# A change to a kernel

A Trainium2 kernel in Tile. Each change is traced through the code before it is run; then its result is given, and at the end why.

## The inputs

From the reference program:

~~~python
D_MODEL = 1024
BATCH = 1
SEQ = 512
DEPTH = 1
ATTN_HEADS = 8
ATTN_HEAD_DIM = 64
ATTN_WIDTH = ATTN_HEADS * ATTN_HEAD_DIM
DILATED_PATTERNS = ((128, 1), (512, 4), (2048, 16))
ATTN_BLOCK = 128
N_BUCKETS = 32
MAX_DISTANCE = 2048
NEG_INF = -1e30
HGRN_HEADS = 8
HGRN_KEY_DIM = 128
HGRN_VAL_DIM = 128
HGRN_FDIM = HGRN_HEADS * HGRN_KEY_DIM
HGRN_WIDTH = HGRN_HEADS * HGRN_VAL_DIM
HGRN_CHUNK = 64
IN_WIDTH = 4 * ATTN_WIDTH + 2 * HGRN_FDIM + 2 * HGRN_WIDTH + 2 * D_MODEL
EPS = 1e-6
PLE_DIM = 256
N_HEADS_MLA = 8
QK_NOPE_DIM = 64
QK_ROPE_DIM = 32
QK_HEAD_DIM = QK_NOPE_DIM + QK_ROPE_DIM
V_HEAD_DIM = 64
Q_LORA_RANK = 768
KV_LORA_RANK = 256
MLA_WIDTH = N_HEADS_MLA * V_HEAD_DIM
ROPE_BASE = 10000.0
Q_BLOCK = 128
HYENA_WIDTH = 512
FILTER_EMB_DIM = 33
FILTER_ORDER = 64
DECAY_TARGET = 1e-2
FAST_DECAY_PCT = 0.3
SLOW_DECAY_PCT = 1.5
MIX_WIDTH = MLA_WIDTH + HYENA_WIDTH
IN_PROJ_WIDTH = Q_LORA_RANK + KV_LORA_RANK + QK_ROPE_DIM + 3 * HYENA_WIDTH
D_FF = 2816
def setup_inputs(seed=0):
    out = dict(first_inputs(seed))
    for name, value in second_inputs(seed + 1).items():
        if name != "x":
            out[name + "_2"] = value
    for name, value in third_inputs(seed + 2).items():
        if name != "x":
            out[name + "_3"] = value
    return out
def setup_inputs(seed=0):
    import zlib
    import numpy as np
    out = dict(_drawn_inputs(seed))
    spreads = {}
    factors = {}
    for name, (base, spread) in spreads.items():
        noise = np.random.default_rng([zlib.crc32(name.encode()), seed]).standard_normal(out[name].shape)
        drawn = base * np.exp(spread * noise) if base else spread * noise
        out[name] = __import__('jax').numpy.asarray(drawn.astype(out[name].dtype))
    for name, factor in factors.items():
        out[name] = (out[name] * factor).astype(out[name].dtype)
    return out
~~~

## The kernel

This version passes the check below. Parts that the changes do not touch are left out, as marked.

~~~python
import math
from contextlib import ExitStack
import numpy as np
import concourse.bass as bass
import concourse.tile as tile
from concourse import mybir
from concourse.masks import make_identity
F32 = mybir.dt.float32
F32R = mybir.dt.float32r
I32 = mybir.dt.int32
AF = mybir.ActivationFunctionType
ALU = mybir.AluOpType
# ... lines 13 to 19 left out
def tiles_T(w, ksplit):
# ... lines 21 to 23 left out
    for nk in ksplit:
        out.append(np.ascontiguousarray(a[:, :, k0 : k0 + nk]).reshape(N // P, P, nk * P))
# ... lines 26 to 38 left out
class K:
# ... lines 40 to 47 left out
        self.pp = ctx.enter_context(tc.tile_pool(name="ps", bufs=1, space=PSUM))
# ... lines 49 to 63 left out
    def v(self, key, i=0, n=1, rows=P):
        o = self.vecmap[key]
        return self.vec[0:rows, o + i : o + i + n]
# ... lines 67 to 69 left out
        r = self.wp.tile([P, 1024], F32, tag="wraw", bufs=self.WRAW, name=self.name("wr"))
# ... lines 71 to 77 left out
        hi = self.wp.tile([P, 1024], F32R, tag="whi", bufs=self.WHL, name=self.name("wh"))
# ... lines 79 to 84 left out
    def acc_T(self, ps, w, act, nk, start=True, stop=True, m=P, n=T, k0=0):
# ... lines 86 to 93 left out
        ps = self.bank(tag, bufs)
# ... lines 95 to 128 left out
    def split_scaled(self, pr, src, g, p=P):
        nc = self.nc
        hi, l = pr
        nc.scalar.activation(out=hi[:p], in_=src, func=AF.Copy, scale=g)
        nc.vector.scalar_tensor_tensor(
            out=l[:p], in0=src, scalar=g, in1=hi[:p].bitcast(F32), op0=ALU.mult, op1=ALU.subtract
        )
        return pr
# ... lines 137 to 148 left out
        ps = self.bank(tag, bufs)
# ... lines 150 to 169 left out
        ps = self.bank("t", 2)
# ... lines 171 to 181 left out
    def __init__(self, k, pool, bufs=1):
# ... lines 183 to 193 left out
        ps = k.bank("t", 2)
# ... lines 195 to 200 left out
        ps = k.bank("t", 2)
# ... lines 202 to 204 left out
class Norm:
# ... lines 206 to 208 left out
    def add(self, x):
        i = len(self.pairs)
        self.pairs.append(self.k.split_scaled(self.mk(i), x, self.g(i)))
# ... lines 212 to 230 left out
def consts1():
# ... lines 232 to 241 left out
    for H in LV:
        m = (s // (2 * H) == t // (2 * H)) & (s % (2 * H) < H) & (t % (2 * H) >= H)
        ms.append(m.reshape(P, 64 // H, 2, H)[:, :, 1].reshape(P, 64))
    ms.append(s == t)
# ... lines 246 to 285 left out
        ps = k.bank("t", 2)
# ... lines 287 to 296 left out
    def __init__(self, k, pool, part, bufs=4, direct=()):
        self.k, self.part, self.pool, self.bufs, self.direct = k, part, pool, bufs, direct
        self.n, self.r, self.acc, self.ps = 0, {}, None, None
# ... lines 300 to 326 left out
        ps = self.bank()
# ... lines 328 to 335 left out
def start(k, early):
    nc = k.nc
    with k.tc.tile_pool(name="b1s", bufs=1) as pool:
# ... lines 339 to 343 left out
        for i in range(NK):
            x = pool.tile([P, T], F32, tag=f"x{i}", name=f"x{i}")
            nc.sync.dma_start(out=x, in_=k.aps["xT"][i])
            xs.append(x)
# ... lines 348 to 388 left out
        for i in range(NK):
# ... lines 390 to 394 left out
            h.append((hi, lo))
    return h, tab
def attn1(k, h, tab, oa, op):
    nc = k.nc
    with k.tc.tile_pool(name="a1", bufs=1) as p:
        vt = {}
        gate = Ada(k, p, 2, 2)
        def proj(pr):
# ... lines 403 to 409 left out
            for hh in range(2):
# ... lines 411 to 414 left out
                kp.append(kt)
# ... lines 416 to 430 left out
        def scores(pr, q, kp):
            res = []
            for hh in range(2):
# ... lines 434 to 466 left out
                res.append((pt, off))
            return res
        def values(pr, pts, v, z2):
# ... lines 470 to 480 left out
                    e = p.tile([P, T], F32, tag="pT", bufs=3, name=k.name("pT"))
# ... lines 482 to 486 left out
            f = p.tile([P, T], F32, tag="of", bufs=2, name=k.name("of"))
            nc.vector.scalar_tensor_tensor(out=f, in0=po, scalar=0.5, in1=z2, op0=ALU.mult, op1=ALU.mult)
            oa.append(k.split(k.pair(op, f"oa{pr}"), f))
# ... lines 490 to 497 left out
def hgrn(k, h, ob, op):
    nc = k.nc
    with k.tc.tile_pool(name="hg", bufs=1) as p:
# ... lines 501 to 619 left out
        def values(hd, AD, Q, S, v, z2):
# ... lines 621 to 638 left out
            f = p.tile([P, T], F32, tag="of", bufs=2, name=k.name("of"))
            nc.vector.scalar_tensor_tensor(out=f, in0=ps, scalar=k.hog, in1=z2, op0=ALU.mult, op1=ALU.mult)
            ob.append(k.split(k.pair(op, f"ob{hd}"), f, lo="g"))
# ... lines 642 to 653 left out
def block1_end(k, h, oa, ob, gate, xp, done):
    nc = k.nc
    xs = []
    for i in range(NK):
        x = xp.tile([P, T], F32, tag=f"x{i}", name=k.name("x"))
        nc.scalar.dma_start(out=x, in_=k.aps["xT"][i])
        xs.append(x)
    with k.tc.tile_pool(name="b1e", bufs=1) as p:
        y = []
        for n in range(NK):
            sg = []
            for nm in ("ga", "gb"):
# ... lines 666 to 669 left out
                sg.append(s)
# ... lines 671 to 677 left out
            y.append(k.split(k.pair(p, f"y{n}"), f))
# ... lines 679 to 727 left out
def prep2(i):
# ... lines 729 to 755 left out
    vec = [
# ... lines 757 to 763 left out
        ("ona", cols(i["out_norm_attn_2"][0])),
        ("onh", cols(i["out_norm_hyena_2"][0])),
# ... lines 766 to 773 left out
    for j in range(3):
        vec.append((f"scw{j}", cols(i["short_conv_w_2"][0][j])))
        vec.append((f"fcw{j}", cols(i["ffn_conv_w_2"][0][j])))
# ... lines 777 to 787 left out
class Early2:
# ... lines 789 to 800 left out
    def load0(self, p):
# ... lines 802 to 811 left out
        for i in range(NT):
            self.dec.append(self.p.tile([P, T], F32, tag="dec", bufs=4, name=k.name("dec")))
            nc.sync.dma_start(out=self.dec[i], in_=k.aps["c_dec"][i])
        self.pa = [k.split(k.pair(p, f"pa{i}"), pt[:, i], lo="g") for i in range(2)]
    def load_fw(self, f):
        self.cw.append(self.k.raw(self.k.aps["c_fw"][f]))
# ... lines 818 to 820 left out
        ps = k.bank("s", 2)
# ... lines 822 to 832 left out
    def emb(self, ns):
        k, p, nc = self.k, self.p, self.k.nc
        for n in ns:
# ... lines 836 to 841 left out
            self.e.append(e)
# ... lines 843 to 853 left out
    def filt(self, t):
        k, p, nc = self.k, self.p, self.k.nc
        fb = []
        for j in range(2):
# ... lines 858 to 862 left out
            fb.append(f)
        if t == 0:
            nc.gpsimd.memset(fb[1][0:1, :], 0.0)
        for op, l, nm in ((ALU.add, self.sm, "sm"), (ALU.subtract, self.df, "df")):
# ... lines 867 to 869 left out
            l.append(k.split(k.pair(p, f"{nm}{t}"), s, lo="v" if add else "g"))
# ... lines 871 to 887 left out
class TwoNorms:
# ... lines 889 to 893 left out
    def add(self, x):
        k, i = self.k, len(self.pairs)
        self.pairs.append(k.split_scaled(k.A(i), x, self.gg[:, i : i + 1]))
# ... lines 897 to 916 left out
def load_x(k, pool, src):
    xs = []
    for i in range(NK):
        x = pool.tile([P, T], F32, tag=f"x{i}", name=k.name("x"))
        k.nc.scalar.dma_start(out=x, in_=src[i])
        xs.append(x)
    return xs
def mix2(k, h, r12, bc, kf, xp, x1, done):
    nc = k.nc
    V, G, S = nc.vector, nc.gpsimd, nc.scalar
    with k.tc.tile_pool(name="m2", bufs=1) as p:
# ... lines 928 to 938 left out
        for j in range(2):
# ... lines 940 to 945 left out
            tabs.append(tb)
        def tmp(bufs=8, n=T, tag="tmp"):
# ... lines 948 to 959 left out
        with k.tc.tile_pool(name="m2a", bufs=1) as pa:
            def latent(nm, n, g):
                out, acc = [], None
                for i in range(n):
                    ps = k.proj_T([k.aps[nm][i]], h)
                    out.append(k.split_scaled(k.pair(pa, f"{nm}{i}"), ps, k.v(g, i)))
# ... lines 966 to 1032 left out
            return k.rsqrt(ss, 8, 1.0 / 96)
        def head_scale(x, w, pe, t, r):
            V.tensor_tensor(
                out=x[:, t, :, :w], in0=x[:, t, :, :w], in1=r[:, :, None].to_broadcast([P, 8, w]), op=ALU.mult
            )
            if pe is not None:
                V.tensor_tensor(
                    out=x[:, t, :, 64:96], in0=pe[:, t : t + 1, :].to_broadcast([P, 8, 32]),
                    in1=r[:, :, None].to_broadcast([P, 8, 32]), op=ALU.mult,
                )
        bp = k.ctx2.enter_context(k.tc.tile_pool(name="m2b", bufs=1))
        B = lambda i: k.pair(bp, f"B{i}")
        with k.tc.tile_pool(name="m2d", bufs=1) as pd:
            norms = [(kt, 64, kpr, t) for t in range(NT)] + [(qh, 96, None, t) for t in range(NT)]
            def turned(i, u):
                ps = k.bank("t", 2)
                for t in range(NT):
                    nc.tensor.transpose(ps[:, t * P : (t + 1) * P], u[:, t * P : (t + 1) * P], k.ident)
                for t in range(NT):
                    if i == 0:
                        un[t] = B(t)
                    s = slice(i * P, (i + 1) * P)
                    S.copy(out=un[t][0][:, s], in_=ps[:, t * P : (t + 1) * P])
                    V.tensor_tensor(
                        out=un[t][1][:, s], in0=ps[:, t * P : (t + 1) * P], in1=un[t][0][:, s].bitcast(F32), op=ALU.subtract
                    )
            us, fs = [], []
            for i in range(4):
                a = uh(8 + i)
                fs += [head_sums(*norms[2 * i]), head_sums(*norms[2 * i + 1])]
                b = uh(4 + i)
                u = tmp()
                V.tensor_tensor(out=u, in0=a, in1=b, op=ALU.mult)
                S.dma_start(out=su[i], in_=u)
                us.append(u)
                if i:
                    turned(i - 1, us[i - 1])
                for j in (2 * i, 2 * i + 1):
                    head_scale(*norms[j], fs[j])
            rotate(qh[:, :, :, 64:80], qh[:, :, :, 80:96], tabs[0], 8)
            def gate0(i):
                t = uh(i)
                S.dma_start(out=sx0[i], in_=t)
            gate0(0)
            Y = [None] * 8
            def forward(f):
                hi, lo = k.w(k.aps["c_fw"][f])
                ab, kk = [], []
                for j in range(2):
                    ps = k.bank()
                    k.acc_T(ps, (hi[:, j * 512 :], lo[:, j * 512 :]), un, NT)
                    ab.append(ps)
                    t = tmp()
                    S.dma_start(out=t, in_=kf[j, f])
                    kk.append(t)
                m = [tmp() for j in range(2)]
                V.tensor_tensor(out=m[0], in0=ab[0], in1=kk[0], op=ALU.mult)
                V.tensor_tensor(out=m[1], in0=ab[1], in1=kk[1], op=ALU.mult)
                G.tensor_tensor(out=m[0], in0=m[0], in1=m[1], op=ALU.subtract)
                V.tensor_tensor(out=kk[1], in0=ab[0], in1=kk[1], op=ALU.mult)
                V.tensor_tensor(out=kk[0], in0=ab[1], in1=kk[0], op=ALU.mult)
                G.tensor_tensor(out=kk[0], in0=kk[0], in1=kk[1], op=ALU.add)
                Y[f] = k.split(k.A(f), m[0])
                Y[4 + f] = k.split(k.A(4 + f), kk[0])
            ym = []
            hacc = [None]
            def inverse(half):
                ps = [k.bank(), k.bank()]
                for f in range(8):
                    wi = k.w(k.aps["c_inv"][f], 512)
                    for j in range(2):
                        c = 2 * half + j
                        a, b = (y[:, c * P : (c + 1) * P] for y in Y[f])
                        k.mm(ps[j], a, wi[0][:, :T], f == 0, False)
                        k.mm(ps[j], a, wi[1][:, :T], False, False)
                        k.mm(ps[j], b, wi[0][:, :T], False, f == 7)
                for j in range(2):
                    c = 2 * half + j
                    u, x0 = tmp(), tmp()
                    S.dma_start(out=u, in_=su[c])
                    S.dma_start(out=x0, in_=sx0[c])
                    V.scalar_tensor_tensor(out=u, in0=u, scalar=k.v("hbias", c), in1=ps[j], op0=ALU.mult, op1=ALU.add)
                    G.tensor_tensor(out=u, in0=u, in1=x0, op=ALU.mult)
                    ym.append(k.split_scaled(B(4 + c), u, k.v("onh", c)))
                    hacc[0] = k.sq_add(hacc[0], c, u)
            gs = pd.tile([P, 1], F32, tag="gs", name="gs")
            V.tensor_scalar(out=gs, in0=k.v("gq"), scalar1=96**-0.5, scalar2=None, op0=ALU.mult)
            def heads(hd):
                res = []
                for x, g, nm in ((qh, gs, "qT"), (kt, k.v("gk"), "kT")):
                    ps = k.bank("t", 2)
                    for t in range(NT):
                        nc.tensor.transpose(ps[0:96, t * P : (t + 1) * P], x[:, t, hd], k.ident)
                    hi = pd.tile([P, T], F32R, tag=nm + "h", bufs=2, name=k.name(nm))
                    lo = pd.tile([P, T], F32R, tag=nm + "l", bufs=2, name=k.name(nm))
                    res.append(k.split_scaled((hi, lo), ps[0:96], g[0:96], p=96))
                return res
            def scores(hd, qT, kT, den):
                pt = []
                st = pd.tile([P, NT], F32, tag="st", bufs=2, name=k.name("st"))
                for i in range(NT):
                    ps = k.bank("s", 2)
                    s = slice(i * P, (i + 1) * P)
                    k.mm(ps, qT[0][0:96, s], kT[0][0:96], True, False)
                    k.mm(ps, qT[0][0:96, s], kT[1][0:96], False, False)
                    k.mm(ps, qT[1][0:96, s], kT[0][0:96], False, True)
                    V.tensor_reduce(out=st[:, i : i + 1], in_=ps, op=ALU.max, axis=mybir.AxisListType.X, negate=True)
                    e = pd.tile([P, T], F32, tag="P", bufs=4, name=k.name("P"))
                    S.activation(out=e, in_=ps, func=AF.Exp, bias=st[:, i : i + 1], accum_out=den[:, i, hd % 2 : hd % 2 + 1])
                    pt.append(e)
                return pt
            ya = []
            aacc = [None]
            def values(hd, pt, po, rows):
                hh = hd % 2
                for j in range(NT):
                    ps = k.bank("t", 2)
                    for i in range(NT):
                        nc.tensor.transpose(ps[:, i * P : (i + 1) * P], pt[i][:, j * P : (j + 1) * P], k.ident)
                    e = pd.tile([P, T], F32, tag="pT", bufs=2, name=k.name("pT"))
                    if j % 2:
                        V.tensor_copy(out=e, in_=ps)
                    else:
                        S.copy(out=e, in_=ps)
                    k.mm(po[hh * 64 : hh * 64 + 64], v[:, j, hd], e, j == 0, j == NT - 1)
                if hh:
                    i = hd // 2
                    y = tmp(1, T, "ya")
                    V.tensor_tensor(out=y, in0=po, in1=rows, op=ALU.mult)
                    ya.append(k.split_scaled(B(i), y, k.v("ona", i)))
                    aacc[0] = k.sq_add(aacc[0], i, y, tag="sg")
            def inverse_sums(den):
                V.reciprocal(out=den, in_=den)
                return spread(den, tmp(1, T, "rows"))
            fill = [
                lambda: (gate0(1), turned(3, us[3])),
                lambda: forward(0),
                lambda: forward(1),
                lambda: (gate0(2), forward(2)),
                lambda: forward(3),
                lambda: (gate0(3), inverse(0)),
                lambda: inverse(1),
            ]
            qk = heads(0)
            spread = HeadRows(k, pd)
            rows = None
            for hd in range(8):
                if hd % 2 == 0:
# ... lines 1181 to 1193 stand in the diff
            for n in range(NK):
                ps = k.proj_T([k.aps[nm][n]], act, nks=(4,))
                if bcn is None:
                    bcn = k.rows(k.rsqrt(k.col_sums(acc), NT, 1.0 / 512))
                t = tmp()
                k.times(t, ps, bcn)
                G.tensor_tensor(out=xs[n], in0=xs[n], in1=t, op=ALU.add)
                if last:
                    done(xs[n])
        k.ctx2.close()
    return xs
def silu2(k, pool, out, x, tag="th", bufs=2):
    nc = k.nc
    th = pool.tile([P, T], F32, tag=tag, bufs=bufs, name=k.name(tag))
    nc.scalar.activation(out=th, in_=x, func=AF.Tanh, scale=0.5)
    nc.vector.scalar_tensor_tensor(out=out, in0=th, scalar=1.0, in1=x, op0=ALU.add, op1=ALU.mult)
def ffn2(k, h, bc, xs, done):
    nc = k.nc
    with k.tc.tile_pool(name="f2", bufs=1) as p:
        tile = lambda tag: p.tile([P, T], F32, tag=tag, bufs=2, name=k.name(tag))
        for half in range(2):
            act = []
            for j in range(11 * half, 11 * half + 11):
                ps = k.proj_T([k.aps["w2upg"][j]], h)
                pu = k.proj_T([k.aps["w2upu"][j]], h)
                g = conv3(k, tile("us"), tile("cg"), ps, bc, "fcw", "fcb", j)
                u = conv3(k, tile("us"), tile("cu"), pu, bc, "fcw", "fcb", 22 + j)
                s = p.tile([P, T], F32, tag="sl", bufs=2, name=k.name("sl"))
                silu2(k, p, s, g)
                nc.vector.scalar_tensor_tensor(out=s, in0=s, scalar=0.5, in1=u, op0=ALU.mult, op1=ALU.mult)
                act.append(k.split(k.pair(p, f"a{j % 11}"), s, lo="g"))
            down(k, [k.aps[f"w2dn{2 * half + i}"] for i in range(2)], act, xs, done if half else None)
def down(k, ws, act, xs, done):
    for n in range(NK):
        ps = k.proj_T([w[n] for w in ws], act, nks=(6, 5))
        k.nc.vector.tensor_tensor(out=xs[n], in0=xs[n], in1=ps, op=ALU.add)
        if done:
            done(xs[n])
def ple(k, xs, xa, early, done):
    nc = k.nc
    with k.tc.tile_pool(name="pl", bufs=1) as p:
        bc = k.rows(early.re)
        hg = p.tile([P, NK], F32, tag="hg", name="hg")
        nc.vector.tensor_scalar(out=hg, in0=k.v("ple_norm", 0, 8), scalar1=0.5, scalar2=None, op0=ALU.mult)
        for n in range(NK):
            e = p.tile([P, T], F32, tag="e", bufs=3, name=k.name("e"))
            nc.scalar.dma_start(out=e, in_=early.ed[n])
            nc.gpsimd.tensor_tensor(out=e, in0=e, in1=bc, op=ALU.mult)
            ps = k.proj_T([k.aps["w2pg"][n]], xa)
            s = p.tile([P, T], F32, tag="sg", bufs=2, name=k.name("sg"))
            nc.scalar.activation(out=s, in_=ps, func=AF.Tanh, scale=0.5)
            nc.vector.scalar_tensor_tensor(out=s, in0=s, scalar=1.0, in1=e, op0=ALU.add, op1=ALU.mult)
            nc.vector.scalar_tensor_tensor(
                out=xs[n], in0=s, scalar=hg[:, n : n + 1], in1=xs[n], op0=ALU.mult, op1=ALU.add
            )
            done(xs[n])
OFF = {(0, 1): 0, (0, 2): 128, (0, 3): 256, (1, 2): 384, (1, 3): 512, (2, 3): 640}
def consts3():
    f32 = np.float32
    s, t = np.arange(P)[:, None], np.arange(P)[None]
    tri = (s <= t).astype(f32)
    mneg = np.where(s <= t, 0.0, -1e30).astype(f32)
    lg = np.log1p(-np.exp2(-5.0 - np.arange(4, dtype=f32))).astype(f32)
    p, u = np.arange(P)[:, None], np.arange(T)[None]
    G = np.where(u >= p, np.exp(lg[:, None, None].astype(np.float64) * (u - p)), 0.0) * 128**-0.5
    invf = (f32(10000.0) ** (-np.arange(0, 128, 2, dtype=f32) / f32(128))).astype(f32)
    sgn = np.where(np.arange(P) < 64, -1.0, 1.0).astype(f32)
    sel = (np.arange(P)[:, None] % 32 == np.arange(12)[None]).astype(f32)
    return {
        "c_tri": tri,
        "c_mneg": mneg,
        "c_G": G.astype(f32),
        "c_rot": np.stack([np.concatenate([invf, invf]), sgn], 1).astype(f32),
        "c_sel": sel,
    }
def prep3(i):
    w = i["w_in_3"][0]
    o = np.cumsum([0, 1536, 768, 768, 12, 768, 1280, 12, 512, 512, 512, 512])
    seg = lambda j: w[:, o[j] : o[j + 1]]
    a = {}
# ... lines 1274 to 1302 left out
    for j in range(4):
        vec.append((f"mcw{j}", cols(i["ml_conv_w_3"][0][j])))
        vec.append((f"ccw{j}", cols(i["ssd_conv_w_3"][0][j])))
# ... lines 1306 to 1422 left out
        ps = k.bank("o", 1)
# ... lines 1424 to 1441 left out
        ps = k.bank(tag, bufs)
# ... lines 1443 to 1446 left out
    for c, ps in prod:
# ... lines 1448 to 1481 left out
        ps = k.proj_T([k.aps["w3o"][hd]], self.h)
# ... lines 1483 to 1522 left out
        ps = k.bank("t", 2)
# ... lines 1524 to 1526 left out
class Ssd:
# ... lines 1528 to 1538 left out
        ps = k.proj_T([k.aps["w3xbc"][i]], self.h)
# ... lines 1540 to 1542 left out
    def group(self, gi):
        k, p = self.k, self.p
        bt = self.xbc(6 + gi, p.tile([P, T], F32, tag="B", bufs=1, name=k.name("B")))
        ct = self.xbc(8 + gi, p.tile([P, T], F32, tag="C", bufs=1, name=k.name("C")))
        for c, ps in causal_T(k, bt, ct):
# ... lines 1548 to 1552 left out
        ps = k.bank("t", 2)
# ... lines 1554 to 1563 left out
        ps = k.proj_T([k.aps["w3z"][pr]], self.h)
# ... lines 1565 to 1646 left out
        ps = k.proj_T([k.aps["w3rg"][hd]], self.h)
# ... lines 1648 to 1658 left out
        for c, ps in causal_T(k, self.kk[hd], self.q[hd]):
# ... lines 1660 to 1687 left out
        ps = k.bank("t", 2)
# ... lines 1689 to 1693 left out
def mix3(k, h, norm, mix):
    nc = k.nc
    with k.tc.tile_pool(name="b3", bufs=1) as sh:
# ... lines 1697 to 1704 left out
        with k.tc.tile_pool(name="ml", bufs=1) as mp:
# ... lines 1706 to 1708 left out
            with k.tc.tile_pool(name="sd", bufs=1) as sp:
# ... lines 1710 to 1714 left out
                fill = [
# ... lines 1716 to 1721 left out
                for hd in range(12):
                    if hd % 2 == 0:
                        po, z = k.bank("o", 1), zn
                    fill.pop(0)()
# ... lines 1726 to 1732 left out
            with k.tc.tile_pool(name="rt", bufs=1) as rp:
                t = Retention(k, h, r, bc, mix, rp, sh)
                fill = [
# ... lines 1736 to 1738 left out
                for hd in range(6):
                    A = m.head(hd)
                    fill.pop(0)()
# ... lines 1742 to 1752 left out
def ffn3(k, h, norm, xs, mk, done):
    nc = k.nc
    with k.tc.tile_pool(name="f3", bufs=1) as p:
        for half in range(2):
            act = []
            for j in range(11 * half, 11 * half + 11):
# ... lines 1759 to 1766 left out
                act.append(k.split(mk(p, j % 11), s, lo="g"))
            down(k, [k.aps[f"w3dn{2 * half + i}"] for i in range(2)], act, xs, done if half else None)
def build(tc, aps, out, vecmap):
    with ExitStack() as ctx:
# ... lines 1771 to 1773 left out
        def xpool():
            c = ExitStack()
            stack.append(c)
            return c.enter_context(tc.tile_pool(name=k.name("x"), bufs=1, side="right"))
        def drop():
            stack.pop().close()
# ... lines 1780 to 1788 left out
        ffn2(k, h, nf2, xs, lambda x: xa.append(k.split(k.A(len(xa)), x)))
        with tc.tile_pool(name="B", bufs=1) as bp:
            B = lambda i: k.pair(bp, f"B{i}")
            n3 = Norm(k, lambda i: k.v("norm_mix_3", i), B)
# ... lines 1793 to 1800 left out
            nf3 = Norm(k, lambda i: k.v("norm_ffn_3", i), B)
# ... lines 1802 to 1812 left out
            ffn3(
                k, h, nf3, xs, lambda p, j: k.A(j) if j < 8 else k.pair(p, f"a{j}"),
                lambda x: acc.append(k.sq_add(acc[-1] if acc else None, len(acc), x)),
# ... lines 1816 to 1823 left out
def kernel(**inputs):
# ... lines 1825 to 1834 left out
    vecs.append(("sel2", (np.arange(P)[:, None] % 32 == np.arange(2)[None]).astype(np.float32)))
# ... lines 1836 to 1849 left out
~~~

## The check

Each version is built for the chip and then run in the instruction-level simulator with its race detector on. The run must end, and the outputs must be finite and agree with the reference within bounds. A version can fail by a data race, a semaphore race, a deadlock, NaN or inf, wrong values, a read of memory that it has not written, or a refusal by the build. The simulator fills memory that was never written with NaN and refuses most reads of bytes that still belong to an earlier tile. Tile gives a tile its slot at its first write; tiles of one tag take their slots in the order in which the code first writes them, while other ready work may be reordered; a deadlock over slots is found when the kernel is built.

## Change 1, to the kernel above

~~~diff
--- before.py
+++ after.py
@@ -1181,13 +1181,13 @@
                     po = k.bank("o", 1)
                     den = pd.tile([P, NT, 2], F32, tag="den", bufs=2, name=k.name("den"))
                 pt = scores(hd, *qk, den)
-                if fill:
-                    fill.pop(0)()
                 if hd < 7:
                     qk = heads(hd + 1)
                 if hd % 2:
                     rows = inverse_sums(den)
                 values(hd, pt, po, rows)
+            for f in fill:
+                f()
         xs = load_x(k, xp(), x1)
         for act, nm, acc, last in ((ym, "w2outh", hacc[0], False), (ya, "w2outa", aacc[0], True)):
             bcn = None
~~~

### Trace

1. There is one hunk, in the `for hd in range(8)` loop of `mix2`. (a) It removes `if fill: fill.pop(0)()`, which ran one entry between `scores` and `heads(hd + 1)` on hd 0 to 6. (b) It adds `for f in fill: f()` after the loop. The moved work is `turned(3, us[3])`, `gate0(1..3)`, `forward(0..3)` and `inverse(0..1)`. It touches PSUM tag "t" (2), the default `k.bank()`, ring "tmp" (8), DRAM `sx0`, and the pairs `un` = B0..B3, A0..A7 and B4..B7. No shape or operand changes.

2. Count and names: `fill` has seven entries and the list is iterated once, so all seven run in the old relative order. `ym` and `hacc[0]` are filled by `inverse` before the tuple `((ym, "w2outh", hacc[0], False), ...)` is evaluated, because the new loop stands above it. The values exist. This closes.

3. DRAM order: `S.dma_start(out=sx0[i], in_=t)` for i=1..3 still comes before `S.dma_start(out=x0, in_=sx0[c])` in `inverse`, with the same relative order inside `fill`. `su[3]` is written before the loop. The hunk leaves those pairs as they were relative to one another.

4. Who holds B0..B3? In `turned`, `if i == 0: un[t] = B(t)` with `B = lambda i: k.pair(bp, f"B{i}")` from pool "m2b" of `bufs=1`. Slices 0, 1 and 2 are written before the loop, through `turned(i - 1, us[i - 1])` for i=1..3. Slice 3 is written by `turned(3, us[3])`, and the readers are `k.acc_T(ps, ..., un, NT)` in `forward(0..3)`. So the first tiles of tags B0..B3 are released only after `forward(3)`.

5. Who else takes these tags? `values` at odd hd has `ya.append(k.split_scaled(B(i), y, k.v("ona", i)))` with i = hd//2. At hd=1 this is a second tile of tag B0. Its first write must wait until the first B0 is released, which is after `forward(3)`. The question is whether `forward(3)` can be moved ahead of the stalled loop work.

6. The old order, by hand. hd=0 runs `turned(3)` before `values(0)`; hd=1, 2, 3 run `forward(0..2)`; hd=4 runs `forward(3)` after `scores(4)` and before `values(4)`. The second B0 write stalls at hd=1, but `scores(4)` needs only "P" slots freed by the transposes in `values(3)`. Those need a `po` for hd 2/3, whose bank is freed by `V.tensor_tensor(out=y, in0=po, in1=rows, ...)` at hd=1, and that multiply does not need B0. So `forward(3)` is reachable, and the stalled split resumes afterwards.

7. The new order. hd=0: `values(0)` runs. hd=1: `y = tmp(1, T, "ya")` takes the sole "ya" slot and po(0/1) is consumed. The split into the new B0 stalls, so y(0) stays live. hd=2: `k.bank("o", 1)` is free and `values(2)` runs. hd=3: the matmuls end, but y(1) wants the one "ya" slot, still held by y(0). The multiply reading po(2/3) therefore cannot run, and the "o" bank stays held.

8. hd=4: po(4/5) needs the "o" bank. In `values(4)`, `k.mm(po[...], v[:, j, hd], e, j == 0, ...)` cannot run. The "pT" tiles have `bufs=2`, so j=0 and j=1 fill them. For j=2 the transposes fill a "t" bank that cannot be copied out, for j=3 a second one. Both "t" banks are then held; any earlier transposes of `heads(5)` precede these and do not help.

9. Can `turned(3)` go around? It opens with `ps = k.bank("t", 2)`, the same tag. First writes of one tag follow code order, and `turned(3)` is now written after every "t" tile of `heads` and `values` through hd=7. Its transposes have no slot before those of `values(4)` are released. `forward(0)` reads slice 3 of every `un[t]` by `acc_T` over NT, so it waits for `turned(3)`, and `forward(3)` does likewise.

10. The ring closes: first B0 release ← `forward(3)` ← `turned(3)` ← "t" banks of `values(4)` ← "pT" ← po(4/5) in the single "o" bank ← y(1) multiply ← "ya" slot of y(0) ← split into the second B0 ← first B0 release. No independent work breaks an edge, and reordering across tags does not help. The bodies of `pair` and `bank` are left out; the printed calls give `bufs=1` for the pool, and 2 and 1 for the banks.

11. Could it instead be a stale read, `forward` reading the new B0? The second B0 is not first written until the old one is released, so the overwrite never occurs. The Trainium skill does not say that tiles of one tag take their slots in code order.

12. Remaining places: `us[3]` lives longer in the "tmp" ring of 8; "ya" and "rows" have their own tags, so no loop line printed adds to that ring. No new operand or engine appears.

13. Ranking: the slot cycle of step 10 holds on every schedule and is met while the kernel is built, before any value is computed. The forecast is a deadlock.

Verdict before the run: it deadlocks (chance of passing: 4 in 100).

### Result

The version deadlocked.

~~~text
DeadlockException: Deadlock detected!
Tile wh1698_8180 (needed by I-8182, InstTensorCopy from kernel.py::80) is waiting for a slot of tag 'whi' of pool 'w' (bufs=3); all of that tag's slots are held by wh1666_8038, wh1679_8090, wh1693_8143.
Tile wr1734_8334 (needed by I-8335, InstDMACopy from kernel.py::71) is waiting for a slot of tag 'wraw' of pool 'w' (bufs=4); all of that tag's slots are held by wr1697_8178, wr1710_8230, wr1724_8283, wr1731_8322.
Tile B01496_7454 (needed by I-7456, InstActivation from kernel.py::132) is waiting for a slot of tag 'B0h' of pool 'm2b' (bufs=1); all of that tag's slots are held by B01374_6964.
Tile ya1550_7632 (needed by I-7633, InstTensorTensor from kernel.py::1161) is waiting for a slot of tag 'ya' of pool 'm2' (bufs=1); all of that tag's slots are held by ya1495_7452.
Tile o1554_7641 (needed by I-7697, InstMatmult from kernel.py::84) is waiting for a slot of tag 'o' of pool 'ps' (bufs=1); all of that tag's slots are held by o1499_7460.
Tile pT1576_7711 (needed by I-7712, InstTensorCopy from kernel.py::1156) is waiting for a slot of tag 'pT' of pool 'm2d' (bufs=2); all of that tag's slots are held by pT1572_7695, pT1574_7703.
Tile t1588_7751 (needed by I-7752, InstMatmult from kernel.py::1125) is waiting for a slot of tag 't' of pool 'ps' (bufs=2); all of that tag's slots are held by t1575_7706, t1577_7714.
If the tiles on a line above must be live at the same time, raise bufs= for their tag or give some of them another tag.
  line 1846, in kernel: with tile.TileContext(nc, schedule_with_timeline_sim=True) as tc:
~~~

## Trying a fix

Step 10 found this ring. I-7456 is `values` splitting into B01496, while B01374, the `un[0]` pair, holds `B0h` until `forward(3)`; ya1495, o1499 and t1575/t1577 follow from it. A repair can keep loop results off `un`'s tags without more space.

~~~diff
--- before.py
+++ after.py
@@ -1114,5 +1114,5 @@
                     V.scalar_tensor_tensor(out=u, in0=u, scalar=k.v("hbias", c), in1=ps[j], op0=ALU.mult, op1=ALU.add)
                     G.tensor_tensor(out=u, in0=u, in1=x0, op=ALU.mult)
-                    ym.append(k.split_scaled(B(4 + c), u, k.v("onh", c)))
+                    ym.append(k.split_scaled(B(c), u, k.v("onh", c)))
                     hacc[0] = k.sq_add(hacc[0], c, u)
             gs = pd.tile([P, 1], F32, tag="gs", name="gs")
@@ -1160,5 +1160,5 @@
                     y = tmp(1, T, "ya")
                     V.tensor_tensor(out=y, in0=po, in1=rows, op=ALU.mult)
-                    ya.append(k.split_scaled(B(i), y, k.v("ona", i)))
+                    ya.append(k.split_scaled(B(4 + i), y, k.v("ona", i)))
                     aacc[0] = k.sq_add(aacc[0], i, y, tag="sg")
             def inverse_sums(den):
~~~

B4 to B7 have no earlier printed user, so each `ya` split runs in the loop and frees its slot. `inverse` takes B0 to B3 only after `forward(3)`, the last reader of `un`, in code order. The same eight tags in pool m2b cost no extra space, and the values are unchanged. The remaining risk is the left-out `sq_add`, whose two sums are now built one after the other and may share a ring. Chance of passing: 92 in 100.

The patched version passed the check.

The run confirms the swap: the patched version builds and its values agree with the reference; it was not run on a chip. The patch cures the fault and gives up no part of the change, and no other printed place needs mending. The left-out `sq_add` caused no failure. Neither hunk was tested alone. The forecast's "same eight tags" miscounts: B0 to B7 are eight pair names, and the message's tag is 'B0h'.

## Why change 1 failed

The rule, that a later tile of a `bufs=1` tag waits for the earlier one's release and that a tag is served in code order, comes from the message and the stated check. Before the change, `forward(3)` ran at hd=4, ahead of `values(4)`, so the stall at the second B0 ended. By the code the two hunks belong together: `ya` and `ym` both live past the loop and need separate tags.

On a chip. The build stops while the instructions are being ordered, so no program exists and nothing reaches a chip.

The trace in hindsight. Steps 5 and 7 to 9 decided it, and they hold. The blocked "pT" copy is at the `S.copy` line, an even j, which fits j=2 in step 8. The blocked "t" tile is a transpose in `heads`, by order `heads(6)`; `turned(3)` stands still later.

Steps 4, 5 and 10 rested on the left-out body of `pair`; the message's one-slot tag of pool "m2b" settles that. Step 10 took the bank counts from printed calls, also confirmed. The trace did not mention the waits on "whi" and "wraw", which lie outside its ring and are likely a by-product: weights of the moved work, blocked. Step 6, on the old order, agrees with the original version passing.

The patched version passed with the fillers still behind the loop, so moving them was not a fault in itself, and the original version passed with B0 to B3 shared: the fault was the two together.

To carry over. When filler work is moved behind a loop, check whether the loop writes a further tile of a tag whose slots are all held by tiles that the filler still has to read, and follow the stall from tag to tag (here "ya", "o", "pT" and "t") to see whether the filler can still get its own slots.
